# A change to a kernel

A Trainium2 kernel in Tile. Each change is traced through the code before it is run; then its result is given, and at the end why.

## The inputs

From the reference program:

~~~python
D_MODEL = 1024
BATCH = 1
SEQ = 256
DEPTH = 1
CHUNK = 64
Q_BLOCK = 128
FOX_HEADS = 8
FOX_HEAD_DIM = 64
FOX_WIDTH = FOX_HEADS * FOX_HEAD_DIM
GLA_HEADS = 4
GLA_KEY_WIDTH = D_MODEL // 2
GLA_VALUE_WIDTH = D_MODEL
GLA_DK = GLA_KEY_WIDTH // GLA_HEADS
GLA_DV = GLA_VALUE_WIDTH // GLA_HEADS
GLA_GATE_RANK = 16
GLA_GATE_TAU = 16.0
N_EXPERTS = 32
TOP_K = 4
D_EXPERT = D_MODEL
SWIGLU_LIMIT = 7.0
SWIGLU_ALPHA = 1.702
EXPERT_BLOCK = 256
NORM_EPS = 1e-5
DEEPNORM_ALPHA = (2 * DEPTH) ** 0.25
DEEPNORM_BETA = (8 * DEPTH) ** -0.25
IN_SPLITS = (FOX_WIDTH, FOX_WIDTH, FOX_WIDTH, FOX_HEADS,
             GLA_KEY_WIDTH, GLA_KEY_WIDTH, GLA_VALUE_WIDTH, GLA_VALUE_WIDTH, GLA_GATE_RANK,
             D_MODEL, D_MODEL)
IN_WIDTH = sum(IN_SPLITS)
kernel_name = "hybrid_fox_gla_moe_deepnorm_adaln"
_drawn_inputs = setup_inputs
def setup_inputs(seed: int = 0) -> dict:
    key = jax.random.key(seed)
    ks = jax.random.split(key, 24)
    L, D, E, F = DEPTH, D_MODEL, N_EXPERTS, D_EXPERT
    def nrm(k, shape, scale):
        return scale * jax.random.normal(k, shape, jnp.float32)
    return {
        "x": nrm(ks[0], (BATCH, SEQ, D), 1.0),
        "c": nrm(ks[1], (BATCH, D), 1.0),
        "w_ada": nrm(ks[2], (L, D, 6 * D), 0.1 * D ** -0.5),
        "b_ada": nrm(ks[3], (L, 6 * D), 0.02),
        "w_in": nrm(ks[4], (L, D, IN_WIDTH), D ** -0.5),
        "fox_f_bias": 2.0 + nrm(ks[5], (L, FOX_HEADS), 0.5),
        "w_gla_gate": nrm(ks[6], (L, GLA_GATE_RANK, GLA_KEY_WIDTH), GLA_GATE_RANK ** -0.5),
        "b_gla_gate": nrm(ks[7], (L, GLA_KEY_WIDTH), 0.1),
        "gla_norm_g": 1.0 + nrm(ks[8], (L, GLA_VALUE_WIDTH), 0.02),
        "w_branch_a": nrm(ks[9], (L, FOX_WIDTH, D), FOX_WIDTH ** -0.5),
        "w_branch_b": nrm(ks[10], (L, GLA_VALUE_WIDTH, D), GLA_VALUE_WIDTH ** -0.5),
        "w_out": nrm(ks[11], (L, D, D), DEEPNORM_BETA * D ** -0.5),
        "ln1_g": 1.0 + nrm(ks[12], (L, D), 0.02),
        "ln1_b": nrm(ks[13], (L, D), 0.02),
        "w_router": nrm(ks[14], (L, D, E), D ** -0.5),
        "b_router": nrm(ks[15], (L, E), 0.01),
        "w_up": nrm(ks[16], (L, E, D, 2 * F), D ** -0.5),
        "b_up": nrm(ks[17], (L, E, 2 * F), 0.01),
        "w_down": nrm(ks[18], (L, E, F, D), DEEPNORM_BETA * F ** -0.5),
        "b_down": nrm(ks[19], (L, E, D), 0.01),
        "ln2_g": 1.0 + nrm(ks[20], (L, D), 0.02),
        "ln2_b": nrm(ks[21], (L, D), 0.02),
    }
def setup_inputs(seed=0):
    import zlib
    import numpy as np
    out = dict(_drawn_inputs(seed))
    spreads = {}
    factors = {'b_gla_gate': 3.204,
     'gla_norm_g': 12.675,
     'b_router': 3.134,
     'b_up': 8.0,
     'b_down': 8.0,
     'ln2_g': 8.733,
     'ln2_b': 8.123}
    for name, (base, spread) in spreads.items():
        noise = np.random.default_rng([zlib.crc32(name.encode()), seed]).standard_normal(out[name].shape)
        drawn = base * np.exp(spread * noise) if base else spread * noise
        out[name] = __import__('jax').numpy.asarray(drawn.astype(out[name].dtype))
    for name, factor in factors.items():
        out[name] = (out[name] * factor).astype(out[name].dtype)
    return out
~~~

## The kernel

This version passes the check below. Parts that the changes do not touch are left out, as marked.

~~~python
from collections import deque
from contextlib import ExitStack
from types import SimpleNamespace
import concourse.bass as bass
import concourse.tile as tile
from concourse import mybir
from concourse.bass import ds
from concourse._compat import with_exitstack
F32 = mybir.dt.float32
F32R = mybir.dt.float32r
BF16 = mybir.dt.bfloat16
I32 = mybir.dt.int32
AF = mybir.ActivationFunctionType
OP = mybir.AluOpType
AX = mybir.AxisListType
D = 1024
T = 256
KC = D // 128
E = 32
CAP = 64
GRP = 2
EPS = 1e-5
ALPHA = 2.0 ** 0.25
NEG = -3.0e38
# ... lines 25 to 42 left out
def rows(ap, n, p=128):
    return bass.AP(tensor=ap.tensor, offset=ap.offset, ap=[[0, p], [1, n]])
def shaped(v, shape, dt=None):
    n = 1
    for s in shape[1:]:
        n *= s
    v = v[0:shape[0], 0:n]
    if dt is not None:
        v = v.bitcast(dt)
    if len(shape) == 3:
        v = v.rearrange("p (a b) -> p a b", a=shape[1])
    elif len(shape) == 4:
        v = v.rearrange("p (a b c) -> p a b c", a=shape[1], b=shape[2])
    return v
# ... lines 57 to 59 left out
def feat(v, k):
    return chunk(v, k, UPJ)
def hidden(v, k):
    return chunk(v, k, DNJ)
class Pace:
    def __init__(self):
        self.at, self.ready, self.last, self.mark, self.region, self.table = {}, {}, {}, 0.0, {}, 2
# ... lines 67 to 88 left out
            if op in ("bn_stats", "tensor_reduce"):
# ... lines 90 to 138 left out
    def when(self, ap):
        return max(self.ready.get(k, ("", 0.0))[1] for k in self.blocks(ap)) + 1.0
# ... lines 141 to 153 left out
        self.at[eng] = end
# ... lines 155 to 168 left out
        self.eng, self.name, self.pace = eng, name, pace
# ... lines 170 to 183 left out
        self.new, self.both, self.mate, self.queue = new, both, mate, queue
        self.free, self.todo, self.got, self.n, self.gone = deque(), deque(), {}, 0, set()
        self.own = {}
    def add(self, *names):
        for n in names:
            self.gone.discard(n)
            self.free.append(n)
        self.pump()
# ... lines 192 to 245 left out
class Bufs:
    def __init__(self, *views):
        self.free = deque(views)
# ... lines 249 to 252 left out
    def now(self, shape=None, dt=None):
        v = self.free.popleft()
        self.used[self.key(v)] = v
        return shaped(v, shape or v.shape, dt)
    def get(self, shape=None, dt=None):
        while not self.free:
            yield
        return self.now(shape, dt)
    def put(self, *ts):
        for t in ts:
            self.free.append(self.used.pop(self.key(t)))
class Tasks:
    def __init__(self, pace, width):
        self.pace, self.width, self.run, self.wait, self.flags = pace, width, [], deque(), set()
    def add(self, gen, *needs):
        self.wait.append((gen, needs))
# ... lines 269 to 275 left out
    def tick(self):
        self.start()
        moved = False
        for item in list(self.run):
            at = self.pace.at
# ... lines 281 to 291 left out
    def need(self, flag):
        self.until(lambda: flag in self.flags)
    def until(self, cond):
        while not cond():
            if not self.tick():
                at = self.pace.at
# ... lines 298 to 302 left out
def block_kernel(ctx, tc, x, c, w_ada, b_ada, w_in, fox_f_bias, w_gla_gate, b_gla_gate, gla_norm_g,
# ... lines 304 to 306 left out
    pace = Pace()
    PE, DVE, ACT, POOL, SP = [Eng(e, n, pace) for e, n in (
        (nc.tensor, "PE"), (nc.vector, "DVE"), (nc.scalar, "ACT"), (nc.gpsimd, "POOL"), (nc.sync, "SP"))]
    for n in ("PE", "DVE", "ACT", "POOL", "DMA"):
        pace.at[n] = 0.0
    xf, outf = x[0], out[0]
    wada, wi = w_ada[0], w_in[0]
    per = ctx.enter_context(tc.tile_pool(name="per", bufs=1, side="left", reuse_waits="tile"))
    psum = ctx.enter_context(tc.tile_pool(name="psum", bufs=1, space=bass.MemoryType.PSUM))
    ctx.enter_context(tc.manual_schedule())
    reg = {}
    mate = {a: b for p in PAIRS for a, b in (p, p[::-1])}
    def both(n):
        ab = next(p for p in PAIRS if n in p)
        t = per.tile([128, 4096], F32, tag="".join(ab), name="".join(ab))
        pace.region[t.tensor.name] = "".join(ab)
# ... lines 323 to 325 left out
    def new(n):
        if n not in mate:
            reg[n] = per.tile([128, 2048], F32, tag=n, name=n)
            pace.region[reg[n].tensor.name] = n
        elif n not in reg:
            both(n)
        return reg[n]
# ... lines 333 to 336 left out
    def small(name, shape, dt=F32):
        return per.tile(shape, dt, name=name, tag=name)
    def cut(name, n, lo=0, cnt=None):
        return [reg[name][:, lo + i * n:lo + (i + 1) * n] for i in range(cnt or (2048 - lo) // n)]
    ring = Ring(new, both, mate, SP)
    for n in OWN:
        new(n)
    V = SimpleNamespace()
    hold = {}
    side = Tasks(pace, WIDTH)
    mm, aux = Bufs(*bank[0:4]), Bufs(*bank[4:8])
# ... lines 348 to 356 left out
    def either(o, a, b, op, bias=0.0):
# ... lines 358 to 361 left out
        PE.matmul(out_, lh, rh, start=start, stop=False, skip_group_check=True)
        PE.matmul(out_, lh, rl, start=False, stop=False, skip_group_check=True)
        PE.matmul(out_, ll, rh, start=False, stop=stop, skip_group_check=True)
# ... lines 365 to 368 left out
    for tb in range(2):
# ... lines 370 to 450 left out
    brow = small("brow", [128, E])
# ... lines 452 to 466 left out
    ident = small("ident", [128, 128])
    DVE.tensor_scalar(ident, jp, 0.0, None, op0=OP.is_equal)
# ... lines 469 to 489 left out
    def bn_tile():
        return per.tile([128, 2, 6], F32, tag="bn", bufs=4, name="bn")
    def mean_var(st):
        mv = per.tile([128, 4], F32, tag="mv", bufs=6, name="mv")
        DVE.bn_aggr(mv[:, 0:2], st.rearrange(FLAT))
        return mv
    def rstd(mv):
        ACT.activation(mv[:, 3:4], mv[:, 1:2], AF.Ln, bias=eps_t)
        ACT.activation(mv[:, 2:3], mv[:, 3:4], AF.Exp, scale=-0.5)
    nT = gst.now([128, 4, T]), gst.now([128, 4, T])
    for tb in range(2):
        st = bn_tile()
        for i in range(2):
            DVE.bn_stats(st[:, i, :], xn[tb][:, i * 512:(i + 1) * 512])
        mv = mean_var(st)
# ... lines 505 to 511 left out
    after = small("after", [128, 128], BF16)
# ... lines 513 to 520 left out
        DVE.tensor_scalar(trio, jp, 0.0, None, op0=OP.is_ge)
        DVE.tensor_scalar(strict, jp, 0.0, None, op0=OP.is_gt)
        DVE.tensor_scalar(after, jp, 0.0, NEG, op0=OP.is_gt, op1=OP.mult)
# ... lines 524 to 528 left out
        DVE.tensor_tensor(xr, pi, ji, op=OP.bitwise_xor)
# ... lines 530 to 532 left out
        DVE.tensor_tensor(tri64, tri64, trio, op=OP.mult)
        upm = consts.now([128, 128])
        DVE.scalar_tensor_tensor(upm, jp, 0.0, xrf, op0=OP.is_gt, op1=OP.mult)
# ... lines 536 to 582 left out
        for tb in tbs:
# ... lines 584 to 654 left out
    for tb in range(2):
        x_T(0, tb)
    pa, pb = aux.now(), aux.now()
    sums = {0: ada_sum(0)}
    ahead = {0: row_parts(0)}
    ada_cols(0, sums.pop(0))
    for tb in range(2):
# ... lines 662 to 682 left out
        for tb in range(2):
# ... lines 684 to 758 left out
        ACT.activation(tmp, tmp, AF.Exp, scale=-1.0)
        ACT.activation(tmp, tmp, AF.Ln, bias=one_t)
        return lambda: DVE.scalar_tensor_tensor(dst, src, 0.0, tmp, op0=OP.min, op1=OP.subtract)
    def gates_task(pf):
# ... lines 763 to 771 left out
        for tb in range(2):
# ... lines 773 to 783 left out
        DVE.tensor_tensor(lsgl, lsg, lsgh, op=OP.subtract)
# ... lines 785 to 787 left out
        for tb in range(2):
# ... lines 789 to 794 left out
        fin, tmp = [], []
        for tb in range(2):
# ... lines 797 to 814 left out
        V.bf = reg["KB"][:, 0:1024]
        V.kdT = shaped(reg["KB"][:, 1024:2048], [128, 2, 4, 128])
        V.b64 = V.bf.rearrange("p (n l) -> p n l", l=64)
        DVE.tensor_copy(V.bf[:, 0:512], ps[0])
        ACT.activation(V.bf[:, 512:1024], ps[1], AF.Copy)
# ... lines 820 to 823 left out
    def nb_task():
        own("NB")
        both("NB")
        V.pick = shaped(reg["NB"][0:8, 0:1024], [8, 8, 128], F32R)
        V.ch, V.cl = [reg["NB"][0:8, lo:lo + 384].bitcast(F32R) for lo in (1024, 1536)]
        ACT.activation(V.pick, ident[0:8, 0:8, None].to_broadcast([8, 8, 128]), AF.Copy)
# ... lines 830 to 834 left out
        for lo, n in ((0, 128), (128, T)):
            ACT.activation(V.ch[:, lo:lo + n], p[0:8, 0:n], AF.Copy, scale=-1.0)
            DVE.scalar_tensor_tensor(V.cl[:, lo:lo + n], p[0:8, 0:n], -1.0, V.ch[:, lo:lo + n],
                                     op0=OP.mult, op1=OP.subtract)
# ... lines 839 to 842 left out
    def diag_task():
        yield pace.when(V.gk) - 1.0
        ps = []
        for tb in range(2):
# ... lines 847 to 850 left out
            ps.append(p)
        yield
        for tb in range(2):
            DVE.tensor_tensor(V.acc[:, tb], ps[tb].rearrange("p (a b) -> p a b", a=4),
                              ident[:, None, :].to_broadcast([128, 4, 128]), op=OP.mult)
        aux.put(*ps)
        yield
    def level_task(L):
# ... lines 859 to 865 left out
        either(e4[:, :, 1, :], b4[:, :, 1, :], ref, OP.subtract)
        either(e4[:, :, 0, :], ref, b4[:, :, 0, :], OP.subtract)
        yield
        ACT.activation(e, e, AF.Exp)
# ... lines 870 to 889 left out
        for tb in range(2):
# ... lines 891 to 896 left out
    def kd_task():
        ACT.activation(ebl.rearrange(FLAT), V.b64[:, :, 63], AF.Exp)
        ed = yield from gle.get()
        either(ed.rearrange("p (n l) -> p n l", l=64), V.b64[:, :, 63:64].to_broadcast([128, 16, 64]), V.b64,
               OP.subtract)
        yield
        ACT.activation(ed, ed, AF.Exp)
# ... lines 904 to 908 left out
        for tb in range(2):
            p = yield from aux.get()
            for h in range(4):
                PE.transpose(p[:, h * 128:(h + 1) * 128], kd[:, h, tb * 128:(tb + 1) * 128], ident)
# ... lines 913 to 915 left out
            ACT.activation(V.kdT[:, tb], p.rearrange("p (a b) -> p a b", a=4), AF.Copy)
# ... lines 917 to 919 left out
    def many(gens, limit, flag):
        todo = deque(gens)
        left = [len(todo)]
        def one(g):
            yield from g
            left[0] -= 1
            if not left[0]:
                side.flags.add(flag)
            elif todo:
                side.run.append([one(todo.popleft()), 0.0])
        for _ in range(min(limit, len(todo))):
            side.run.append([one(todo.popleft()), 0.0])
# ... lines 932 to 934 left out
    def eb_task():
        eb = yield from gle.get()
        ACT.activation(eb, V.bf, AF.Exp)
# ... lines 938 to 943 left out
    def states_task():
        for n in range(3):
            S.append((yield from gst.get([128, 4, 256])))
        for n in range(3):
            tb, r = n // 2, slice((n % 2) * 64, (n % 2) * 64 + 64)
# ... lines 949 to 965 left out
    def gla_out(h):
        o = yield from aux.get()
        o3 = v2(o)
        for tb in range(2):
# ... lines 970 to 974 left out
        ss = per.tile([128, 6], F32, tag="ss", bufs=3, name="ss")
        yb = yield from la.get([128, 2, 256])
        for tb in range(2):
            ACT.activation(yb[:, tb, :], o3[:, tb, :], AF.Square, accum_out=ss[:, tb:tb + 1])
        m, r, t = ss[:, 0:2], ss[:, 2:4], ss[:, 4:6]
        ACT.activation(m, m, AF.Identity, bias=eps_t, scale=1.0 / 256.0)
        ACT.activation(t, m, AF.Ln)
        ACT.activation(r, t, AF.Exp, scale=-0.5)
        DVE.tensor_tensor(t, m, r, op=OP.mult)
        DVE.scalar_tensor_tensor(t, t, -0.5, r, op0=OP.mult, op1=OP.mult)
        DVE.scalar_tensor_tensor(r, t, 1.5, r, op0=OP.add, op1=OP.mult)
        yield
        while "fox" not in side.flags:
            yield
        if h == 0:
            V.ybh = shaped(reg["NB"], [128, 8, T], F32R)
            V.ybl = shaped(own("YB1"), [128, 8, T], F32R)
        while f"gr{h // 2}" not in side.flags:
            yield
        for tb in range(2):
# ... lines 995 to 999 left out
        for vc in range(2):
            for tb in range(2):
                PE.transpose(p[:, vc * T + tb * 128:vc * T + (tb + 1) * 128], yb[:, tb, vc * 128:(vc + 1) * 128], ident)
        la.put(yb)
        yield
        for vc in range(2):
            k = 2 * h + vc
            q = p[:, vc * T:(vc + 1) * T]
            ACT.activation(V.ybh[:, k, :], q, AF.Identity, scale=gng[:, k:k + 1])
            DVE.scalar_tensor_tensor(V.ybl[:, k, :], q, gng[:, k:k + 1], V.ybh[:, k, :], op0=OP.mult, op1=OP.subtract)
# ... lines 1010 to 1014 left out
    def gr_task(i, ps):
        if i == 0:
            V.sgr = shaped(own("YB0"), [128, 4, 2, 256])
        t = V.sgr[:, 2 * i:2 * i + 2]
        for tb in range(2):
# ... lines 1020 to 1022 left out
        for tb in range(2):
            DVE.tensor_tensor(t[:, :, tb, :], t[:, :, tb, :], v2(ps[tb]), op=OP.mult)
        mm.put(*ps)
        yield
        side.flags.add(f"gr{i}")
    def fox(hp):
        while len(aux.free) < 2 or not fb.free:
            yield
        ss = [aux.now(), aux.now()]
        tile_ = fb.now()
# ... lines 1033 to 1038 left out
        for tb in range(2):
            n = 128 * (tb + 1)
            for a in range(2):
                r = slice(a * 64, a * 64 + 64)
# ... lines 1043 to 1047 left out
        sm = per.tile([128, 3, 4], F32, tag="sm", bufs=3, name="sm")
        for i, (a, tb, n, su) in enumerate(units):
            DVE.tensor_reduce(sm[:, 0, i:i + 1], ss[a][:, tb * 128:tb * 128 + n], axis=AX.X, op=OP.max, negate=True)
        yield
        for i, (a, tb, n, su) in enumerate(units):
            ACT.activation(su, ss[a][:, tb * 128:tb * 128 + n], AF.Exp, bias=sm[:, 0, i:i + 1],
                           accum_out=sm[:, 1, i:i + 1])
# ... lines 1055 to 1057 left out
        for i, (a, tb, n, su) in enumerate(units):
            if tb:
                ACT.activation(su, su, AF.Copy, scale=sm[:, 2, i:i + 1])
# ... lines 1061 to 1064 left out
        for a in range(2):
            p = yield from aux.get()
            s0, s1 = units[2 * a][3], units[2 * a + 1][3]
            PE.transpose(p[:, 0:128], s0[:, 0:128], ident)
            PE.transpose(p[:, 128:256], s1[:, 0:128], ident)
            PE.transpose(p[:, 256:384], s1[:, 128:256], ident)
            ps.append(p)
# ... lines 1072 to 1074 left out
        for a in range(2):
            pT = yield from ptb.get([128, 384])
            if a:
                ACT.activation(pT, ps[a][:, 0:384], AF.Copy)
            else:
                DVE.tensor_copy(pT, ps[a][:, 0:384])
            pts.append(pT)
# ... lines 1082 to 1092 left out
        ACT.activation(V.yah[:, hp, :], pya[:, 0:T], AF.Copy)
        DVE.tensor_tensor(V.yal[:, hp, :], pya[:, 0:T], V.yah[:, hp, :], op=OP.subtract)
        aux.put(pya)
        yield
    def fox_all():
        V.yah = shaped(reg["YA"][:, 0:1024], [128, 4, T], F32R)
        V.yal = shaped(reg["YA"][:, 1024:2048], [128, 4, T], F32R)
# ... lines 1100 to 1103 left out
    def finish(name, i, ps, pool=mm):
        if name in ("gq", "gk", "fq", "fk"):
            if name == "fq":
                gate["ga"] = V.fqk = shaped(own("QA"), [128, 8, T])
                V.fq, V.fk = V.fqk[:, 0:4, :], V.fqk[:, 4:8, :]
            elif name == "gq":
                gate["gb"] = V.gqk = shaped(own("QB"), [128, 8, T])
# ... lines 1111 to 1115 left out
        elif name == "fv":
            own("FA")
            V.fv = shaped(reg["FA"][:, 0:1024], wide)
            V.acc = shaped(reg["FA"][:, 1024:2048], [128, 2, 4, 128])
            evac2([V.fv[:, 0, :], V.fv[:, 1, :]], ps, None)
        elif name == "gv":
            if i == 0:
                V.gv = shaped(own("GV"), [128, 2, D])
            s = slice(i * 512, (i + 1) * 512)
            evac2([V.gv[:, 0, s], V.gv[:, 1, s]], ps, None)
        elif name in ("ga", "gb"):
            side.need("fox" if name == "ga" else "gla")
# ... lines 1128 to 1134 left out
        else:
            side.run.append([gr_task(i, ps), 0.0])
# ... lines 1137 to 1153 left out
    side.run.append([gates_task(pf), 0.0])
# ... lines 1155 to 1157 left out
    for s in range(NW):
# ... lines 1159 to 1163 left out
        if s % 4 == 0:
            side.until(lambda: len(mm.free) >= 2)
            ps = [mm.now(), mm.now()]
# ... lines 1167 to 1182 left out
    side.need("gla")
    own("KB")
    both("GV")
    for n in PAIR:
        pair.free.append(reg[n])
    where = {Bufs.key(reg[n]): n for n in PAIR}
    after_gla()
    both("U1")
    ring.add("U1", "U2")
    zx, ln1, late = [], [], []
    def again_task():
        while ring.busy("GL"):
            yield
        own("GL")
        zx.extend(cut("GL", 1024))
        for tb in range(2):
            SP.dma_start(zx[tb], xf[tb * 128:(tb + 1) * 128, :])
        while ring.busy("FA"):
            yield
        own("FA")
        ln1.extend(cut("FA", 512))
        for t, r in zip(cut("FA", 1024), (ln1_g, ln1_b)):
            SP.dma_start(t, rows(r, D))
        side.flags.add("again")
    lrow, bdg, g2s = reg["SP"][:, 0:512], pt, reg["SP"][:, 1536:2048]
    for n in range(2):
        SP.dma_start(bdg[64 * n:64 * n + E], b_down[0][:, n * 512:(n + 1) * 512])
    for j in range(4):
        SP.dma_start(lrow[32 * j:32 * j + 1], (ln2_g if j < 2 else ln2_b)[:, (j % 2) * 512:(j % 2 + 1) * 512])
    g1row = acc_a
    mrh = shaped(reg["YA"][:, 0:1024], wide, F32R)
    mrl = shaped(reg["YA"][:, 1024:2048], wide, F32R)
# ... lines 1215 to 1218 left out
    def rows_task():
        ACT.activation(mrh, modrow, AF.Copy)
        DVE.tensor_tensor(mrl, modrow, mrh, op=OP.subtract)
        yield
        for i in (0, 1, 6, 7):
# ... lines 1224 to 1226 left out
            if i < 2:
                DVE.tensor_scalar(g1row[:, i * 512:(i + 1) * 512], p, 1.0, None, op0=OP.add)
                if i == 1:
                    side.flags.add("g1")
            else:
                r = slice((i - 6) * 64, (i - 6) * 64 + 64)
                DVE.tensor_scalar(g2s[r], p[r], 1.0, None, op0=OP.add)
                r = slice(r.start, r.start + E)
# ... lines 1235 to 1238 left out
        side.flags.add("rows")
    scol = small("scol", [128, 2, KC])
    c1row = small("gT", [128, T])[:, E:2 * E]
    def router_task():
        gT_, cs = small("gT", [128, T]), small("cs", [128, E])
        tmp = shaped(gT_, [128, KC, E])
        for g in range(2):
            p = yield from aux.get()
            for q in range(4):
                PE.transpose(p[:, q * 128:(q + 1) * 128], feat(modrow[:, g, :], q), ident)
# ... lines 1249 to 1253 left out
        def weigh(shift, scale, row):
            DVE.tensor_tensor(tmp, wr, shift[:, :, None].to_broadcast([128, KC, E]), op=OP.mult)
            DVE.tensor_tensor(wr, wr, scale[:, :, None].to_broadcast([128, KC, E]), op=OP.mult)
            yield
            p = yield from aux.get()
            for i, t in enumerate((tmp, wr)):
# ... lines 1260 to 1268 left out
        yield from weigh(scol[:, 0], scol[:, 1], tmp[:, 0, :])
        DVE.tensor_tensor(brow, brow, tmp[:, 0, :], op=OP.add)
        yield from weigh(gbcol[:, 1], gbcol[:, 0], c1row)
        yield
        side.flags.add("router")
    def gate_mul(t, n, ps):
        for q in range(2):
            s = slice(n * 4 + q * 2, n * 4 + q * 2 + 2)
            DVE.tensor_tensor(t[:, s, :], t[:, s, :], v2(ps[q]), op=OP.mult)
    def merge(n):
        if n == 0:
            ring.idle("GS", "GX")
            both("GS")
            late.extend(shaped(reg[r], [128, 8, T], F32R) for r in ("GS", "GX"))
        mh, ml = late
        for q in range(2):
            s = slice(n * 4 + q * 2, n * 4 + q * 2 + 2)
            a, b = gate["ga"][:, s, :], gate["gb"][:, s, :]
            DVE.tensor_tensor(b, b, a, op=OP.add)
            ACT.activation(mh[:, s, :], b, AF.Copy)
            DVE.tensor_tensor(ml[:, s, :], b, mh[:, s, :], op=OP.subtract)
    NA, NB_, NO = NW + 4, NW + 12, NW + 20
    prev = None
    def preps(s, ahead):
        for q in range(s, min(s + ahead, NO)):
            if q not in parts and pair.free and slots[q][0] in ring.got and (
                    q <= s + 1 or pace.when(ring[slots[q][0]]) < pace.at["ACT"]):
                prep(q)
    side.add(again_task())
    side.add(router_task(), "ada")
    side.add(rows_task(), "ada", "a")
    for s in range(NW, NB_):
        preps(s, AHEAD)
        if prev:
            prev()
            prev = None
        a = s < NA
        i = s - NW if a else s - NA
        nk = 4 if a else 8
        n, k0 = i // (nk // 2), (i % (nk // 2)) * 2
        if k0 == 0:
            ps = [mm.now(), mm.now()]
        if a:
            mm_T(ps, parts[s], k0, lambda k: (V.yah[:, k, :], V.yal[:, k, :]), nk)
        else:
            mm_T(ps, parts[s], k0, lambda k: (V.ybh[:, k, :], V.ybl[:, k, :]), nk)
        used(s)
        if k0 == nk - 2:
            def prev(a=a, n=n, ps=ps):
                gate_mul(gate["ga"] if a else gate["gb"], n, ps)
                mm.put(*ps)
                if not a:
                    merge(n)
        if s == NA - 1:
            side.flags.add("a")
        side.tick()
    prev()
    ring.add("YB1", "NB")
    u2 = cut("QA", 1024)
    x1T = shaped(reg["QB"], [128, KC, T])
    gates = small("gates", [128, 2, E])
    rk = small("rk", [128, 2, E])
    msk = small("msk", [128, 2, E], BF16)
    iot = small("iot", [128, 2, CAP])
# ... lines 1333 to 1339 stand in the diff
        return shaped(reg["W0"][:, 1024:1280], [128, 2, GRP, CAP])
    def group_onehots(g, tb):
        DVE.tensor_tensor(onehots()[:, tb], iot[:, 0:1, :].to_broadcast([128, GRP, CAP]),
                          rk[:, tb, g * GRP:(g + 1) * GRP, None].to_broadcast([128, GRP, CAP]), op=OP.is_equal)
    def gather_part(p, k, tb):
        PE.matmul(p[:, (k % 4) * 128:(k % 4 + 1) * 128], feat(u2[tb], k),
                  onehots()[:, tb].rearrange(FLAT), start=(tb == 0 and k % 4 == 0), stop=(tb == 1),
                  skip_group_check=True)
    def slots_out(e, p, k0):
        for i in range(4):
            k = k0 + i
            d, q = V.xT[:, k].rearrange("p e b -> p (e b)"), p[:, i * 128:(i + 1) * 128]
            if e == "ACT" or i % 2:
                ACT.activation(d, q, AF.Identity, bias=scol[:, 0, k:k + 1], scale=scol[:, 1, k:k + 1])
# ... lines 1354 to 1500 stand in the diff
        preps(s, AHEAD)
        mm_N([pz[0][n], pz[1][n]], parts[s], k0, m_of, KC, tbs)
        if 1 in tbs:
            used(s)
            if s == NO - 1 or NO - 1 in parts:
                for t in [t for t in pair.free if Bufs.key(t) in where]:
# ... lines 1507 to 1522 stand in the diff
    gT = small("gT", [128, T])
    ACT.preload_act_table(AF.Sigmoid)
    turn = {}
    place = dict(gl=("W0", 1280, 256, 1), li=("W0", 1536, 256, 1), sg=("W0", 1792, 256, 1),
                 hs=("W1", 0, 1024, 1), os=("W1", 1024, 512, 1), act=("W1", 1536, 512, 1),
                 og=("SP", 512, 256, 2), G=("SP", 1024, 256, 2))
    def part(name):
        r, lo, n, cnt = place[name]
        j = turn[name] = (turn.get(name, -1) + 1) % cnt
        return reg[r][:, lo + j * n:lo + (j + 1) * n]
    hb, Tb, yb_, ob, mb = Bufs(*bank[0:2]), Bufs(*bank[4:6]), Bufs(*bank[6:8]), Bufs(bank[2]), Bufs(bank[3])
    def gate_rows(gate_, rank):
        og = v2(part("og"))
        for tb in range(2):
            DVE.tensor_scalar(og[:, tb, :], iot.rearrange(FLAT), rank(tb), gate_(tb),
                              op0=OP.is_equal, op1=OP.mult)
        return og
    def two_banks(i):
        pools = (ob, mb) if i else (yb_, yb_)
        p = [q.now() for q in pools]
        return p, lambda: [q.put(t) for q, t in zip(pools, p)]
    def gather_group():
        p, put = two_banks(0)
        for i in range(2):
            for k in range(4 * i, 4 * i + 4):
                for tb in range(2):
                    gather_part(p[i], k, tb)
            slots_out("ACT", p[i], 4 * i)
        put()
    def scatter_rows(og):
        pg = mb.now([128, 2, 128])
        for tb in range(2):
            PE.transpose(pg[:, tb, :], og[:, tb, :], ident)
        G = v2(part("G"))
        ACT.activation(G, pg, AF.Copy)
        mb.put(pg)
        return G
    def up_proj(wu, xs, after):
        h = [hb.now(), hb.now()]
        for k in range(KC):
            w = wu(k)
            for n in range(2):
                for s in range(2):
                    PE.matmul(h[n][s * 64:(s + 1) * 64, :], xs(k), w[:, s * 2 + n, :],
                              start=(k == 0), stop=(k == KC - 1))
            after(k)
        hs = part("hs")
        ACT.activation(hs[:, 0:512], h[0], AF.Copy)
        DVE.tensor_copy(hs[:, 512:1024], h[1])
        hb.put(*h)
        return hs
    def hidden_T(hs):
        ps = []
        for hf in range(2):
            p = Tb.now([128, 4, 2, CAP])
            for q in range(4):
                k = hf * 4 + q
                PE.transpose(p[:, q].rearrange(FLAT), hidden(hs, k), ident)
            ps.append(p)
        return ps
    def act_fn(ps, bup, a=None):
        a = (part("act") if a is None else a).rearrange("p (a b) -> p a b", a=KC)
        for hf in range(2):
            gl, li, sg = [part(n).rearrange("p (a b) -> p a b", a=4) for n in ("gl", "li", "sg")]
            DVE.tensor_tensor(gl, ps[hf][:, :, 0, :], bup[:, hf * 4:hf * 4 + 4].to_broadcast([128, 4, CAP]),
                              op=OP.add)
            DVE.tensor_scalar(gl, gl, LIMIT, None, op0=OP.min)
            ACT.activation(sg, gl, AF.Sigmoid, scale=SWA)
            DVE.tensor_tensor(li, ps[hf][:, :, 1, :],
                              bup[:, 8 + hf * 4:12 + hf * 4].to_broadcast([128, 4, CAP]), op=OP.add)
# ... lines 1593 to 1598 left out
    def down_proj(wd, a, after):
        o = ob.now()
# ... lines 1601 to 1607 left out
        DVE.tensor_tensor(os_, o, g2s, op=OP.mult)
        ob.put(o)
        return os_
    def add_out(tb, n, p):
        s = slice(n * 512, (n + 1) * 512)
        DVE.tensor_tensor(zx[tb][:, s], p, zx[tb][:, s], op=OP.add)
    def scatter_mm(p, G, os_, tb, s, start=True, stop=True):
# ... lines 1615 to 1617 left out
        for tb in range(2):
# ... lines 1619 to 1624 left out
    def bias_out():
        for tb in range(2):
            py, put = two_banks(tb)
            for n in range(2):
                r = slice(64 * n, 64 * n + E)
# ... lines 1630 to 1633 left out
    def overflow():
        names = [n for n in ring.free]
        rot = [shaped(reg[names[12]][:, i * 128:i * 128 + 128], [128, 2, E + 1]) for i in range(2)]
        bn = reg[names[12]][0:2, 1024:2048]
        bu = shaped(reg[names[12]][:, 384:512], [128, 16, 1])
        rp = reg[names[12]][:, 512:514]
        tmp = shaped(reg[names[12]][:, 640:768], [128, 2, E])
        oh = shaped(reg[names[12]][:, 768:896], [128, 2, CAP])
# ... lines 1642 to 1644 left out
        with tc.For_i(0, E, 1) as e:
            wu, wd = [], []
            for k in range(KC):
                t = shaped(reg[names[k]], [128, 4, 512])
                n = 128 * UPJ
                SP.dma_start(t, w_up[0, ds(e, 1), k // UPJ * n:k // UPJ * n + n, :]
                             .rearrange("o (p j) (a b) -> (o p) j a b", j=UPJ, a=4)[:, k % UPJ])
                wu.append(t)
            for k in range(4):
                t = shaped(reg[names[KC + k]], [128, 2, D])
                n = 128 * DNJ
                SP.dma_start(t, w_down[0, ds(e, 1), k // 2 * n:k // 2 * n + n, :]
                             .rearrange("o (p h j) n -> (o p) h j n", h=2, j=2)[:, k % 2])
                wd.append(t)
            SP.dma_start(bn, b_up[0, ds(e, 1), :].rearrange("o (s n) -> (o s) n", s=2))
            pb = mb.now()
            for k in range(KC):
                PE.transpose(pb[:, k * 2:k * 2 + 2], hidden(bn, k), ident[0:2, 0:2])
            DVE.tensor_copy(bu[:, :, 0].rearrange("p (s k) -> p k s", s=2), pb[:, 0:16].rearrange("p (k s) -> p k s", s=2))
            mb.put(pb)
            for i in range(1, T // CAP):
                DVE.tensor_scalar(rp, rot[0][:, :, 0], -float(CAP * i), None, op0=OP.add)
# ... lines 1667 to 1669 left out
                q = mb.now([128, KC, CAP])
                for k in range(KC):
                    for tb in range(2):
                        PE.matmul(q[:, k, :], feat(u2[tb], k), oh[:, tb, :],
                                  start=(tb == 0), stop=(tb == 1))
                xs = reg[names[13]][:, 0:512].rearrange("p (a b) -> p a b", a=KC)
                for k in range(KC):
                    ACT.activation(xs[:, k, :], q[:, k, :], AF.Identity, bias=scol[:, 0, k:k + 1],
                                   scale=scol[:, 1, k:k + 1])
# ... lines 1679 to 1683 left out
            for r in rot:
                DVE.tensor_copy(tmp, r[:, :, 1:E + 1])
                DVE.tensor_copy(r[:, :, 0:E], tmp)
    acts, Gs = {}, {}
    stats = [small(f"st{tb}", [128, 4, 6]) for tb in range(2)]
    def down(e):
        return down_proj(lambda k: rows_at(down_i[e], k, D), acts.pop(e), lambda k: rows_done(down_i[e], k))
    def sums_in_psum(tb):
        p = [(hb if tb else yb_).now() for _ in range(2)]
        for s in range(2):
            PE.matmul(p[s], ident, zx[tb][:, s * 512:(s + 1) * 512], start=True, stop=False, skip_group_check=True)
        return p
    def out_stats(tb, s, h):
        DVE.bn_stats(stats[tb][:, 2 * h + s, :], py[tb][s][:, h * 256:(h + 1) * 256])
    def down_last(e, before):
        a, o, os_ = acts.pop(e), ob.now(), reg["W1"][:, 0:512]
        def down_quarter(h, q):
# ... lines 1701 to 1706 left out
            if q:
                c = slice(h * 256, (h + 1) * 256)
                DVE.tensor_tensor(os_[:, c], o[:, c], g2s[:, c], op=OP.mult)
        def add_half(h):
            c = slice(h * 256, (h + 1) * 256)
# ... lines 1712 to 1719 left out
        for tb in range(2):
# ... lines 1721 to 1730 left out
    def ln2_rows(t):
        for j in range(4):
            p = (ob, mb)[j % 2].now()
            PE.matmul(p, ones[32 * j:32 * j + 1, :], lrow[32 * j:32 * j + 1, :], start=True, stop=True)
            ACT.activation(t[:, j * 512:(j + 1) * 512], p, AF.Copy)
            (ob, mb)[j % 2].put(p)
        return [t[:, j * 512:(j + 1) * 512] for j in range(4)]
    for e in range(E):
# ... lines 1739 to 1743 left out
        hs = up_proj(lambda k: rows_at(up_i[e], k, 2048).rearrange("p (a b) -> p a b", a=4),
                     lambda k: V.xT[:, k, e % GRP, :], lambda k: rows_done(up_i[e], k))
        og = rows_of(e)
        turnover = e % GRP == GRP - 1 and not last
        if turnover:
            for tb in range(2):
                group_onehots(e // GRP + 1, tb)
        if last:
            hT = hidden_T(hs)
            acts[e] = act_fn(hT, bupT[:, :, e:e + 1], reg["W0"][:, 0:512])
            py.append(sums_in_psum(1))
        if e:
            os_ = down(e - 1)
        else:
            for tb in range(2):
                PE.matmul(cnt[0:1, 0:E], onesb[:, 0:1], msk[:, tb, :], start=(tb == 0), stop=(tb == 1))
                for n in range(2):
                    PE.matmul(gt_p[64 * n:64 * n + E, tb * 128:(tb + 1) * 128], gates[:, tb, :], ident,
                              start=True, stop=True)
            for tb in range(2):
                ACT.activation(zx[tb], zx[tb], AF.Copy, scale=ALPHA)
# ... lines 1765 to 1782 left out
    most = nc.values_load(cmi[0:1, 0:1], min_val=0, max_val=T,
                          skip_runtime_bounds_check_because="a count of at most T tokens")
    with tc.If(most > CAP):
        for tb in range(2):
            for n in range(2):
                DVE.tensor_copy(zx[tb][:, n * 512:(n + 1) * 512], py[tb][n])
            (hb if tb else yb_).put(*py[tb])
        overflow()
        for tb in range(2):
            (hb if tb else yb_).now()
            (hb if tb else yb_).now()
            for n in range(2):
                PE.matmul(py[tb][n], ident, zx[tb][:, n * 512:(n + 1) * 512], start=True, stop=True)
# ... lines 1796 to 1798 left out
    mvs = [mean_var(st) for st in stats]
    for tb in (1, 0):
        mv = mvs[tb]
        rstd(mv)
        if tb:
            DVE.scalar_tensor_tensor(mv[:, 3:4], mv[:, 0:1], -1.0, mv[:, 2:3], op0=OP.mult, op1=OP.mult)
    for tb, n in ((1, 1), (0, 0), (0, 1), (1, 0)):
        mv, y = mvs[tb], zx[tb][:, n * 512:(n + 1) * 512]
        if tb and n:
            ACT.activation(y, py[tb][n], AF.Identity, bias=mv[:, 3:4], scale=mv[:, 2:3])
            POOL.tensor_tensor(y, y, ln2gb[n], op=OP.mult)
            POOL.tensor_tensor(y, y, ln2gb[2 + n], op=OP.add)
        else:
            DVE.scalar_tensor_tensor(y, py[tb][n], mv[:, 0:1], ln2gb[n], op0=OP.subtract, op1=OP.mult)
            DVE.scalar_tensor_tensor(y, y, mv[:, 2:3], ln2gb[2 + n], op0=OP.mult, op1=OP.add)
        (ACT if tb and n else SP).dma_start(outf[tb * 128:(tb + 1) * 128, n * 512:(n + 1) * 512], y)
T0, T1 = (0,), (1,)
ORDER = [((0, 1), j) for j in range(4)] + [(T0, j) for j in range(4, 8)] + [(T1, j) for j in range(4, 8)]
ONCE = ("GS", "GX", "GL", "FA", "LQ")
# ... lines 1818 to 1829 left out
def kernel(**inputs):
# ... lines 1831 to 1837 left out
    for name in _INS:
        a = _np.ascontiguousarray(inputs[name])
        arrays[f"in_{name}_dram"] = a
        args.append(nc.dram_tensor(f"in_{name}_dram", a.shape, _mybir.dt.from_np(a.dtype), kind="ExternalInput").ap())
    for i, (shape, dtype) in enumerate(_OUTS):
        dt = _mybir.dt.from_np(_np.dtype(dtype))
        args.append(nc.dram_tensor(f"out_{i}_dram", shape, dt, kind="ExternalOutput").ap())
# ... lines 1845 to 1849 left out
~~~

## The check

Each version is built for the chip and then run in the instruction-level simulator with its race detector on. The run must end, and the outputs must be finite and agree with the reference within bounds. A version can fail by a data race, a semaphore race, a deadlock, NaN or inf, wrong values, a read of memory that it has not written, or a refusal by the build. The simulator fills memory that was never written with NaN and refuses most reads of bytes that still belong to an earlier tile. Tile gives a tile its slot at its first write; tiles of one tag take their slots in the order in which the code first writes them, while other ready work may be reordered; a deadlock over slots is found when the kernel is built.

## Change 1, to the kernel above

~~~diff
--- before.py
+++ after.py
@@ -1333,7 +1333,6 @@
     POOL.iota(iot, pattern=[[0, 2], [1, CAP]], base=-int(FAR), channel_multiplier=0,
               allow_small_or_imprecise_dtypes=True)
     pz = [[mm.now(), mm.now()] for tb in range(2)]
-    px = []
     def m_of(k, t):
         return late[0][:, k, t], late[1][:, k, t]
     def onehots():
@@ -1354,147 +1353,111 @@
             else:
                 DVE.tensor_scalar(d, q, scol[:, 1, k:k + 1], scol[:, 0, k:k + 1], op0=OP.mult, op1=OP.add)
     V.raw = {}
-    def zT_task(tb):
-        z = zx[tb]
-        for n in range(2):
-            while f"z{tb}{n}" not in side.flags:
-                yield
-            yield pace.when(z[:, n * 512:(n + 1) * 512]) - 0.85
-            p = yield from mm.get()
-            for q in range(4):
-                PE.transpose(p[:, q * 128:(q + 1) * 128], feat(z, n * 4 + q), ident)
-            side.flags.add(f"zT{tb}{n}")
-            ACT.activation(x1T[:, n * 4:n * 4 + 4, tb * 128:(tb + 1) * 128],
-                           p.rearrange("p (a b) -> p a b", a=4), AF.Copy)
-            mm.put(p)
-        while not ("rows" in side.flags and "router" in side.flags):
-            yield
-        if tb:
-            ring.add("AM")
-        yield
-        p = yield from mm.get()
+    def transposed(tb, n):
+        p = mm.now()
+        for q in range(4):
+            PE.transpose(p[:, q * 128:(q + 1) * 128], feat(zx[tb], n * 4 + q), ident)
+        ACT.activation(x1T[:, n * 4:n * 4 + 4, tb * 128:(tb + 1) * 128],
+                       p.rearrange("p (a b) -> p a b", a=4), AF.Copy)
+        mm.put(p)
+    def raw_mm(tb):
+        p = V.raw[tb] = mm.now()
         for k in range(KC):
             j = 32 * (k % 4)
             PE.matmul(p[j:j + 32, 0:128], wr[:, k, :], x1T[:, k, tb * 128:(tb + 1) * 128], start=(k < 4),
                       stop=(k >= 4))
-        lT = reg["SP"][:, 1024 + tb * 128:1152 + tb * 128]
-        yield pace.at["PE"] + 0.2
+    def raw_sum(tb):
+        p, lT = V.raw[tb], reg["SP"][:, 1024 + tb * 128:1152 + tb * 128]
         ACT.activation(lT, p[:, 0:128], AF.Copy)
-        yield
         PE.matmul(p[:, 256:256 + E], lT, stack, start=True, stop=True)
-        V.raw[tb] = p
-        side.flags.add(f"raw{tb}")
     def ss_tile():
         return per.tile([128, 6], F32, tag="ss", bufs=3, name="ss")
-    def squares(z, tmp, sums):
-        mv = per.tile([128, 4], F32, tag="mv", bufs=6, name="mv")
+    def mv_tile():
+        return per.tile([128, 4], F32, tag="mv", bufs=6, name="mv")
+    def mean_of(sums):
+        mv = mv_tile()
         DVE.tensor_scalar(mv[:, 0:1], sums[:, 0:1], sums[:, 1:2], 1.0 / D, op0=OP.add, op1=OP.mult)
         DVE.tensor_scalar(sums[:, 2:3], mv[:, 0:1], -1.0, None, op0=OP.mult)
+        return mv
+    def var_of(z, tmp, sums, mv):
         ACT.activation(tmp, z, AF.Square, bias=sums[:, 2:3], accum_out=sums[:, 3:4])
         ACT.activation(mv[:, 1:2], sums[:, 3:4], AF.Copy, scale=1.0 / D)
-        return mv
-    def z_task(tb):
+    sums1, norm1, norm2 = [ss_tile(), ss_tile()], {}, {}
+    st1 = bn_tile()
+    def z_half(tb, n, sums):
+        z, s, zt = zx[tb], slice(n * 512, (n + 1) * 512), u2[tb][:, 0:512]
+        DVE.tensor_tensor(zt, pz[tb][n], g1row[:, s], op=OP.mult)
+        mm.put(pz[tb][n])
+        if tb:
+            DVE.scalar_tensor_tensor(z[:, s], z[:, s], ALPHA, zt, op0=OP.mult, op1=OP.add)
+            DVE.bn_stats(st1[:, n, :], z[:, s])
+        else:
+            DVE.scalar_tensor_tensor(z[:, s], z[:, s], ALPHA, zt, op0=OP.mult, op1=OP.add,
+                                     accum_out=sums[:, n:n + 1])
+    def halves(tb):
+        return [(zx[tb][:, n * 512:(n + 1) * 512], n) for n in range(2)]
+    def centred(tb):
+        for h, n in halves(tb):
+            DVE.scalar_tensor_tensor(h, h, norm1[tb][:, 0:1], ln1[n], op0=OP.subtract, op1=OP.mult)
+    def scaled(tb):
+        for h, n in halves(tb):
+            DVE.scalar_tensor_tensor(h, h, norm1[tb][:, 2:3], ln1[2 + n], op0=OP.mult, op1=OP.add,
+                                     accum_out=sums1[tb][:, n:n + 1])
+    def z_task():
         while not ("g1" in side.flags and "again" in side.flags):
             yield
-        z, u, st, sums = zx[tb], u2[tb], bn_tile(), ss_tile()
-        lg, l2, ex = [small(f"{n}{tb}", [128, E + 4]) for n in ("lg", "l2", "ex")]
-        t8, nm = small(f"t8{tb}", [128, 8]), small(f"nm{tb}", [128, 4])
-        DVE.memset(lg[:, E:E + 4], NEG)
-        for n in range(2):
+        sums = ss_tile()
+        for tb, n in ((0, 0), (1, 0), (0, 1)):
             while f"pz{tb}{n}" not in side.flags:
                 yield
-            s, zt = slice(n * 512, (n + 1) * 512), u[:, 0:512]
-            DVE.tensor_tensor(zt, pz[tb][n], g1row[:, s], op=OP.mult)
-            mm.put(pz[tb][n])
-            if tb:
-                DVE.scalar_tensor_tensor(z[:, s], z[:, s], ALPHA, zt, op0=OP.mult, op1=OP.add)
-                DVE.bn_stats(st[:, n, :], z[:, s])
-            else:
-                DVE.scalar_tensor_tensor(z[:, s], z[:, s], ALPHA, zt, op0=OP.mult, op1=OP.add,
-                                         accum_out=sums[:, n:n + 1])
-            side.flags.add(f"z{tb}{n}")
+            z_half(tb, n, sums)
             if n:
-                mv = mean_var(st) if tb else squares(z, u, sums)
-                rstd(mv)
+                norm1[tb] = mean_of(sums)
+                var_of(zx[tb], u2[tb], sums, norm1[tb])
+                rstd(norm1[tb])
+            yield pace.when(zx[tb][:, n * 512:(n + 1) * 512]) - 0.85
+            while not mm.free:
+                yield
+            transposed(tb, n)
             yield
-        while not all(f"zT{tb}{n}" in side.flags for n in range(2)):
-            yield
-        h = [z[:, i * 512:(i + 1) * 512] for i in range(2)]
-        if tb:
-            st = bn_tile()
-        DVE.scalar_tensor_tensor(h[0], h[0], mv[:, 0:1], ln1[0], op0=OP.subtract, op1=OP.mult)
-        DVE.scalar_tensor_tensor(mv[:, 3:4], mv[:, 0:1], -1.0, mv[:, 2:3], op0=OP.mult, op1=OP.mult)
-        if tb:
-            DVE.scalar_tensor_tensor(h[0], h[0], mv[:, 2:3], ln1[2], op0=OP.mult, op1=OP.add)
-        else:
-            sums = ss_tile()
-            DVE.scalar_tensor_tensor(h[0], h[0], mv[:, 2:3], ln1[2], op0=OP.mult, op1=OP.add, accum_out=sums[:, 0:1])
-        ACT.activation(h[1], h[1], AF.Identity, bias=mv[:, 3:4], scale=mv[:, 2:3])
-        yield
-        DVE.tensor_tensor(h[1], h[1], ln1[1], op=OP.mult)
-        if tb:
-            DVE.tensor_tensor(h[1], h[1], ln1[3], op=OP.add)
-            for n in range(2):
-                DVE.bn_stats(st[:, n, :], h[n])
-            ring.add("FA")
-            m1 = mean_var(st)
-        else:
-            DVE.scalar_tensor_tensor(h[1], h[1], 1.0, ln1[3], op0=OP.mult, op1=OP.add, accum_out=sums[:, 1:2])
-        while f"raw{tb}" not in side.flags:
-            yield
-        if not tb:
-            m1 = squares(z, u, sums)
-        rstd(m1)
-        if not tb:
-            yield pace.at["ACT"] - 0.3
-        while f"raw{tb}" not in side.flags:
-            yield
+        centred(0)
+        yield
+        scaled(0)
+        side.flags.add("z0")
+    def routes(tb):
+        lg, l2, ex = lgs[tb], *[small(f"{n}{tb}", [128, E + 4]) for n in ("l2", "ex")]
+        t8, nm = small(f"t8{tb}", [128, 8]), small(f"nm{tb}", [128, 4])
         p = V.raw[tb]
-        DVE.scalar_tensor_tensor(lg[:, 0:E], p[:, 256:256 + E], mv[:, 2:3], c1row, op0=OP.mult, op1=OP.add)
-        DVE.scalar_tensor_tensor(lg[:, 0:E], lg[:, 0:E], m1[:, 2:3], brow, op0=OP.mult, op1=OP.add)
+        DVE.scalar_tensor_tensor(lg[:, 0:E], p[:, 256:256 + E], norm1[tb][:, 2:3], c1row, op0=OP.mult, op1=OP.add)
+        DVE.scalar_tensor_tensor(lg[:, 0:E], lg[:, 0:E], norm2[tb][:, 2:3], brow, op0=OP.mult, op1=OP.add)
         mm.put(p)
         DVE.max(t8, lg[:, 0:E])
         DVE.memset(t8[:, 4:8], NEG)
         DVE.match_replace(l2, t8, lg, TAKEN)
         DVE.tensor_tensor(msk[:, tb, :], l2[:, 0:E], lg[:, 0:E], op=OP.not_equal)
-        DVE.scalar_tensor_tensor(m1[:, 3:4], m1[:, 0:1], -1.0, m1[:, 2:3], op0=OP.mult, op1=OP.mult)
-        DVE.tensor_scalar(nm[:, 0:1], t8[:, 0:1], -1.0, None, op0=OP.mult)
-        ACT.activation(u, z, AF.Identity, bias=m1[:, 3:4], scale=m1[:, 2:3])
-        ACT.activation(ex[:, 0:E], lg[:, 0:E], AF.Exp, bias=nm[:, 0:1])
-        yield pace.when(msk[:, tb, :]) - 0.85
-        p = yield from mm.get()
+        p = mm.now()
         if tb:
             PE.matmul(p[:, 0:E], onesb, msk[:, 0, :], start=True, stop=False)
         PE.matmul(p[:, 0:E], strict, msk[:, tb, :], start=(tb == 0), stop=True)
         DVE.scalar_tensor_tensor(rk[:, tb, :], msk[:, tb, :], -FAR, p[:, 0:E], op0=OP.mult, op1=OP.add)
         mm.put(p)
-        while "out" not in side.flags:
-            yield
         group_onehots(0, tb)
-        yield
-        for i in range(2):
-            if tb == 0:
-                px.append((yield from aux.get()))
-            yield pace.when(u) - 0.8
-            while tb and f"half{i}" not in side.flags:
-                yield
-            for k in range(4 * i, 4 * i + 4):
-                gather_part(px[i], k, tb)
-            side.flags.add(f"half{i}")
-            if tb:
-                slots_out("both", px[i], 4 * i)
-                aux.put(px[i])
-        side.flags.add(f"placed{tb}")
+        return lg, ex, t8, nm
+    def shares(tb, lg, ex, t8, nm):
+        DVE.tensor_scalar(nm[:, 0:1], t8[:, 0:1], -1.0, None, op0=OP.mult)
+        ACT.activation(ex[:, 0:E], lg[:, 0:E], AF.Exp, bias=nm[:, 0:1])
         DVE.scalar_tensor_tensor(ex[:, 0:E], ex[:, 0:E], 1.0, msk[:, tb, :], op0=OP.mult, op1=OP.mult,
                                  accum_out=nm[:, 1:2])
         DVE.reciprocal(nm[:, 2:3], nm[:, 1:2])
         DVE.tensor_scalar(gates[:, tb, :], ex[:, 0:E], nm[:, 2:3], None, op0=OP.mult)
-        yield
-        side.flags.add(f"routed{tb}")
-    side.add(z_task(0))
-    side.add(z_task(1))
-    side.add(zT_task(0), "again")
-    side.add(zT_task(1), "again")
+    def minus_mean(mv):
+        DVE.scalar_tensor_tensor(mv[:, 3:4], mv[:, 0:1], -1.0, mv[:, 2:3], op0=OP.mult, op1=OP.mult)
+    def rows_normed(tb):
+        ACT.activation(u2[tb], zx[tb], AF.Identity, bias=norm2[tb][:, 3:4], scale=norm2[tb][:, 2:3])
+    lgs = [small(f"lg{tb}", [128, E + 4]) for tb in range(2)]
+    for lg in lgs:
+        DVE.memset(lg[:, E:E + 4], NEG)
+    side.add(z_task())
     order = ORDER
     for tbs, j in order:
         s, n, k0 = NB_ + j, j // 4, j % 4 * 2
@@ -1507,16 +1470,49 @@
                     pair.free.remove(t)
                     ring.add(where[Bufs.key(t)])
         if (tbs, j) == order[-1]:
-            V.xT = shaped(new("W0"), [128, KC, GRP, CAP])
-            new("W1")
-            side.flags.add("out")
             ring.add("GS", "GX", "W2")
         if k0 == 6:
             side.flags.update(f"pz{tb}{n}" for tb in tbs)
         side.tick()
-    side.need("routed0")
-    side.need("routed1")
+    for flag in ("z0", "rows", "router"):
+        side.need(flag)
+    V.xT = shaped(new("W0"), [128, KC, GRP, CAP])
+    new("W1")
+    raw_mm(0)
+    norm2[0] = mean_of(sums1[0])
+    var_of(zx[0], u2[0], sums1[0], norm2[0])
+    z_half(1, 1, None)
+    ring.add("AM")
+    norm1[1] = mean_var(st1)
+    rstd(norm2[0])
+    raw_sum(0)
+    rstd(norm1[1])
+    transposed(1, 1)
+    raw_mm(1)
     ring.add("QB")
+    centred(1)
+    minus_mean(norm2[0])
+    scaled(1)
+    ring.add("FA")
+    rows_normed(0)
+    raw_sum(1)
+    norm2[1] = mean_of(sums1[1])
+    var_of(zx[1], u2[1], sums1[1], norm2[1])
+    rstd(norm2[1])
+    route = [routes(0)]
+    px = [aux.now() for _ in range(2)]
+    for k in range(KC):
+        gather_part(px[k // 4], k, 0)
+    minus_mean(norm2[1])
+    rows_normed(1)
+    route.append(routes(1))
+    for i in range(2):
+        for k in range(4 * i, 4 * i + 4):
+            gather_part(px[i], k, 1)
+        slots_out("both", px[i], 4 * i)
+        aux.put(px[i])
+    for tb in range(2):
+        shares(tb, *route[tb])
     cnt, gt_p = bank[2:4]
     cm = small("cm", [1, 1])
     cmi = small("cmi", [1, 1], I32)
~~~

### Trace

1. The diff, hunk by hunk.
- Hunk 1 drops `px = []`.
- Hunk 2 replaces the tasks `zT_task(tb)` and `z_task(tb)` by plain helpers plus one `z_task()`. It adds `sums1 = [ss_tile(), ss_tile()]` (tag `ss`, `bufs=3`), `st1` (tag `bn`, `bufs=4`), `norm1` and `norm2` (tag `mv`, `bufs=6`), and hoists the `lg` memsets. It touches the `mm` banks 0 to 3, `zx`, `u2`, `x1T`, `reg["SP"][:, 1024:1280]` and `ln1`.
- Hunk 3 moves `new("W0")` and `new("W1")` behind the `ORDER` loop and writes the rest as straight-line code, with `ring.add` of `AM`, `QB` and `FA` at new points and `px` taken from `aux`.

2. Build-time count of `mm` banks. `pz` takes all four with `mm.now()`. The flags arrive as `pz00` and `pz10` at j=3, `pz01` at (T0, 7), `pz11` at (T1, 7).
- Trip (0,0): `mm.put(pz[0][0])` leaves one free; `transposed` takes it and returns it.
- Trip (1,0): two free. Trip (0,1): three free at `z0`.
- `raw_mm(0)` leaves 2, `z_half(1, 1, None)` gives 3, `transposed(1, 1)` returns its bank, and `raw_mm(1)` leaves 2.
- `routes(0)` puts one, takes one and puts it back: 3. `routes(1)` ends at 4.
Can `popleft` meet an empty deque? The minimum is 1, guarded by `while not mm.free: yield`, so it cannot. All four banks are back before `hb`, `ob` and `mb` are built on banks 0 to 3. `px` needs two `aux` banks after the needs for `rows` and `router`; the `put` lines of those tasks are left out.

3. `z_half(1, 1, None)`. With tb=1 the `bn_stats` branch runs and `sums` is never indexed. `pz[1][1]` is read after the last `mm_N`, which the loop has emitted. `g1row` and `zx` are covered by `need("z0")`, whose task first waited for `g1` and `again`.

4. Tag `ss`, three slots, order of first writes.
- `sums` of `z_task`: first written by `accum_out=sums[:, n:n + 1]` in trip (0,0), last read by `ACT.activation(mv[:, 1:2], sums[:, 3:4], ...)` in `var_of`.
- `sums1[0]`: first written in `scaled(0)`, read in `mean_of` and `var_of`.
- `sums1[1]`: first written in `scaled(1)`.
That is three tiles for three slots. The four `gla_out` tiles have their last printed use before `gla`. Slots come at the first write, so the early `ss_tile()` calls hold nothing and no cycle forms. Columns 0 and 1 come from the accumulations, column 2 from `mean_of`, column 3 from `var_of`, each before its read.

5. Tags `mv` and `bn`. Four `mv` tiles are live: `norm1[0]`, `norm2[0]`, `norm1[1]`, `norm2[1]`. The two early tiles of the x normalisation bring that to six. The two final `mvs` reuse slots whose printed readers lie far earlier. `st1[:, 0]` is written in trip (1,0) and `st1[:, 1]` in `z_half(1, 1)`; `mean_var(st1)` follows both.

6. Columns of the `mv` tiles. `rstd` reads column 1 and writes 3 (Ln), then 2. For `norm1[0]`: column 0 from `mean_of`, 1 from `var_of`, 2 from `rstd`. For `norm2[tb]`, `minus_mean` overwrites column 3 after `rstd(norm2[tb])` and before `rows_normed(tb)`. The order is `rstd(norm2[0])`, `minus_mean(norm2[0])`, `rows_normed(0)`, and likewise for 1. `routes` reads only column 2 of both tiles.

7. Raw z must be transposed before it is normalised in place. For tb=0, `transposed(0, 0)` and `transposed(0, 1)` are emitted inside the loop and `centred(0)` after it. For tb=1, `transposed(1, 0)` runs in the task and `transposed(1, 1)` precedes `centred(1)`. Tile orders each DVE overwrite behind the PE reads of those bytes. `var_of(zx[0], ...)` for `norm1[0]` sees both raw halves, since it sits under `if n:`.

8. Values of LayerNorm 1. `centred` gives `(h - mean) * ln1[n]` and `scaled` gives `h * rstd + ln1[2 + n]`. `ln1` is `cut("FA", 512)`: gain halves at 0 and 1, bias halves at 2 and 3. The removed path for half 1 computed `(h*rstd - mean*rstd) * ln1[1] + ln1[3]`, the same quantity. For tb=1 the second statistics now use mean `(s0 + s1) / 1024` and variance `sum((z - mean)^2) / 1024`, which is the biased variance over all D columns.

9. `u2` as scratch. `zt = u2[tb][:, 0:512]` and the `tmp` of `var_of` are dead before `rows_normed(tb)` writes all 1024 columns. `var_of(zx[1], u2[1], ...)` precedes `rows_normed(1)`. The gathers read `u2[0]` after `rows_normed(0)` and `u2[1]` after `rows_normed(1)`.

10. Router matmuls.
- `raw_mm`: k=0..3 write partitions 0, 32, 64, 96 with `start`; k=4..7 accumulate in the same quadrants. The Trainium skill, "PSUM — Partial Sum Buffer", states that `first_mm` clears bits only for the bank and the quadrants written, so the four groups are independent.
- `raw_sum` copies `p[:, 0:128]` to `lT`; its `start=True` matmul reads `lT`, so it follows the copy.
- `wr` is final after `need("router")`. All `x1T` columns of tb are written before `raw_mm(tb)`.

11. Ring releases. `ring.add("QB")` follows `raw_mm(1)`, the last printed read of `x1T`; later transposes take `u2` or `hs`. `ring.add("FA")` follows `scaled(1)`, the last read of `ln1` for both tb. `ring.add("AM")` follows `z_half(1, 1)`, the last read of `g1row`, and the `rows` and `router` needs. What `AM` holds is left out.

12. Gather accumulation in `px`. Pass tb=0: k=0 starts `px[0]` and clears its bits; k=1..3 find clear bits in columns 128 to 511 and overwrite; k=4 starts `px[1]`. Pass tb=1 has no `start` and adds on set bits. Between the passes the only `start` matmul, in `routes(1)`, targets an `mm` bank. `onehots()` is `W0[:, 1024:1280]`, written by `group_onehots(0, tb)` inside `routes(tb)` before each pass, after `new("W0")`. `V.xT` takes columns 0 to 1023 (8 × 2 × 64), so the two do not overlap.

13. Ranks and shares. `routes(1)` reads `msk[:, 0, :]`, written in `routes(0)`. `shares` now runs late and reads `t8[:, 0:1]`, `lg` and `msk`. The memset touches only `t8[:, 4:8]`, and `match_replace` writes `l2`, so the maximum survives. Tags carry tb, so the two routes do not alias. `gates` is written before the expert loop. The `lg` tail is memset once per tile, before `match_replace` reads it.

14. Legality. `scalar_tensor_tensor` with a pointer scalar and `accum_out` has SBUF operands starting at partition 0. Each DVE instruction in `routes` and `z_half` has one PSUM tensor input. No POOL instruction gains a PSUM operand. Removed waits were Python flags (`zT`, `raw`, `half`, `out`), and steps 7, 10 and 12 show emission order replacing each. `placed` and `routed` have no printed reader left. Space does not grow: the set of tags is unchanged.

15. Weighing. No printed line yields a fault: bank counts stay positive, the `ss` tiles fit three slots, and each read has an earlier writer. The riskiest new access is the refill of `QB` and `FA` after their earlier release; `raw_mm(1)` before `ring.add("QB")` and `scaled(1)` before `ring.add("FA")` close it. Residual doubt lies in left-out lines (`Ring`, the `aux` returns, `AM`). The forecast is that this version passes.

Verdict before the run: it passes the check (chance of passing: 82 in 100).

### Result

The version passed the check. It also gave the right result on a Trainium2 chip.

## Why change 1 passed

A near version read memory that it had not written, or went out of bounds:

~~~text
RuntimeError: Attempt to read data for sbuf tensor lg0_2804 (id: 103) accessed memory that's potentially conflicting with
  - lg0_2595 (line 338, id: 89)
~~~

From that version to this one:

~~~diff
--- before.py
+++ after.py
@@ -1426,5 +1426,5 @@
         side.flags.add("z0")
     def routes(tb):
-        lg, l2, ex = [small(f"{n}{tb}", [128, E + 4]) for n in ("lg", "l2", "ex")]
+        lg, l2, ex = lgs[tb], *[small(f"{n}{tb}", [128, E + 4]) for n in ("l2", "ex")]
         t8, nm = small(f"t8{tb}", [128, 8]), small(f"nm{tb}", [128, 4])
         p = V.raw[tb]
@@ -1455,6 +1455,7 @@
     def rows_normed(tb):
         ACT.activation(u2[tb], zx[tb], AF.Identity, bias=norm2[tb][:, 3:4], scale=norm2[tb][:, 2:3])
-    for tb in range(2):
-        DVE.memset(small(f"lg{tb}", [128, E + 4])[:, E:E + 4], NEG)
+    lgs = [small(f"lg{tb}", [128, E + 4]) for tb in range(2)]
+    for lg in lgs:
+        DVE.memset(lg[:, E:E + 4], NEG)
     side.add(z_task())
     order = ORDER
~~~

The most fragile place is the tail of `lg`. The tile has `E + 4` = 36 columns. `routes` writes only `lg[:, 0:E]`, columns 0 to 31, while `DVE.match_replace(l2, t8, lg, TAKEN)` reads all 36. Columns 32 to 35 come only from the memset, which the change moved out of `z_task`.

The deciding rule has two sources. From the code: `small` returns `per.tile(...)`, so each call makes a new tile, even under the same name. From the check and the message: most reads of bytes that still belong to an earlier tile are refused, and this one was.

The near version called `small(f"lg{tb}", ...)` once for the memset and again in `routes`. The message names two tiles, `lg0_2804` being read and `lg0_2595` conflicting. It names no instruction; the reader is likely `match_replace`, the one printed instruction that reads beyond column 31 of `lg`.

This version makes the tiles once, `lgs = [small(f"lg{tb}", [128, E + 4]) for tb in range(2)]`, memsets through those handles, and takes `lgs[tb]` in `routes`. Writer and reader share one tile. The kernel before the change was protected the same way: one `lg` inside `z_task` served both the memset and `match_replace`. The near version on a chip: not run.

The trace in hindsight. The forecast was right. Step 13 touched the deciding place, "memset once per tile", without quoting `lgs[tb]`; step 15 ranked the `QB` and `FA` refills as riskier.

Step 11, "later transposes take `u2` or `hs`": the printed ones read `og`, `hs` and `bn`; `u2` feeds matmuls. None reads `x1T`, so the conclusion stands.

Step 14, "Each DVE instruction in `routes` and `z_half` has one PSUM tensor input": two in `routes` and one in `z_half` do; the rest have none. Its sentence "Removed waits were Python flags" is also too narrow: the `z{tb}{n}` flags, the bank waits `mm.get()` and `aux.get()` and several `pace` yields went too; step 2 covers the banks.

Steps 2 (`aux` returns) and 11 (`AM`) rested on left-out lines, as did the `Ring` doubt of step 15. The pass and the chip result settle these for the test inputs.

To carry over. When a change moves an initialising write such as a memset away from its reader, check that both use the same tile object. A second `small(...)` call with the same name makes a new tile, so any column that an ordinary read such as `match_replace` takes from it must be written through that new handle.
